# A change to a kernel

A Trainium2 kernel in Tile for eight cores. Each change is traced through the code before it is run; then its result is given, and at the end why.

## The reference

~~~python
import jax, jax.numpy as jnp
from jax import lax
import numpy as np
D_MODEL = 1024
BATCH = 1
SEQ = 1024
DEPTH = 1
PLE_DIM = 256
HG_HEADS = 4
HG_DK = 128
HG_DV = 128
HG_KW = HG_HEADS * HG_DK
HG_VW = HG_HEADS * HG_DV
HG_CHUNK = 64
FOX_HEADS = 8
FOX_DH = 64
FOX_W = FOX_HEADS * FOX_DH
FOX_BLOCK = 128
D_FF = ((-(-8 * D_MODEL // 3) + 255) // 256) * 256
EPS = 1e-6
OFF_HG_Q = 0
OFF_HG_F = OFF_HG_Q + HG_KW
OFF_HG_I = OFF_HG_F + HG_KW
OFF_HG_G = OFF_HG_I + HG_VW
OFF_FOX_Q = OFF_HG_G + HG_VW
OFF_FOX_K = OFF_FOX_Q + FOX_W
OFF_FOX_V = OFF_FOX_K + FOX_W
OFF_FOX_F = OFF_FOX_V + FOX_W
OFF_GATE = OFF_FOX_F + FOX_HEADS
IN_COLS = OFF_GATE + 2 * D_MODEL
kernel_name = "hgrn2_fox_gated_hybrid"
def rms_norm(x, g):
    xf = x.astype(jnp.float32)
    y = xf * lax.rsqrt(jnp.mean(xf * xf, axis=-1, keepdims=True) + EPS)
    return (y * g.astype(jnp.float32)).astype(x.dtype)
def hgrn2_mixer(q, f_logit, i, g, lb, o_gain):
    B, S, _ = q.shape
    f32 = jnp.float32
    qf = jax.nn.silu(q.astype(f32))
    fg = lb + (1.0 - lb) * jax.nn.sigmoid(f_logit.astype(f32))
    kf = 1.0 - fg
    logf = jnp.log(fg)
    vf = i.astype(f32)
    n = S // HG_CHUNK
    def to_chunks(t, d):
        return t.reshape(B, n, HG_CHUNK, HG_HEADS, d).transpose(1, 0, 3, 2, 4)
    qc = to_chunks(qf, HG_DK)
    kc = to_chunks(kf, HG_DK)
    vc = to_chunks(vf, HG_DV)
    bc = jnp.cumsum(to_chunks(logf, HG_DK), axis=3)
    causal = jnp.tril(jnp.ones((HG_CHUNK, HG_CHUNK), dtype=bool))[:, :, None]
    def step(state, xs):
        qt, kt, vt, bt = xs
        inter = jnp.einsum('bhtc,bhcv->bhtv', qt * jnp.exp(bt), state)
        diff = bt[:, :, :, None, :] - bt[:, :, None, :, :]
        decay = jnp.exp(jnp.where(causal, diff, -jnp.inf))
        scores = jnp.einsum('bhtc,bhsc,bhtsc->bhts', qt, kt, decay)
        intra = jnp.einsum('bhts,bhsv->bhtv', scores, vt)
        b_last = bt[:, :, -1:, :]
        new_state = (jnp.exp(b_last[:, :, 0, :])[..., None] * state
                     + jnp.einsum('bhsc,bhsv->bhcv', kt * jnp.exp(b_last - bt), vt))
        return new_state, inter + intra
    s0 = jnp.zeros((B, HG_HEADS, HG_DK, HG_DV), f32)
    _, o = lax.scan(step, s0, (qc, kc, vc, bc))
    o = o.transpose(1, 0, 3, 2, 4).reshape(B, S, HG_HEADS, HG_DV)
    o = rms_norm(o, o_gain).reshape(B, S, HG_VW)
    o = o * jax.nn.silu(g.astype(f32))
    return o.astype(q.dtype)
def forgetting_attention(q, k, v, f_logit, f_bias, q_gain, k_gain):
    B, S, _ = q.shape
    f32 = jnp.float32
    def heads(t):
        return t.reshape(B, S, FOX_HEADS, FOX_DH).transpose(0, 2, 1, 3)
    qh = rms_norm(heads(q), q_gain).astype(f32)
    kh = rms_norm(heads(k), k_gain).astype(f32)
    vh = heads(v)
    logf = jax.nn.log_sigmoid(f_logit.astype(f32) + f_bias.astype(f32))
    c = jnp.cumsum(logf, axis=1).transpose(0, 2, 1)
    scale = FOX_DH ** -0.5
    outs = []
    for blk in range(S // FOX_BLOCK):
        t0 = blk * FOX_BLOCK
        t1 = t0 + FOX_BLOCK
        s = jnp.einsum('bhtd,bhsd->bhts', qh[:, :, t0:t1], kh[:, :, :t1]) * scale
        s = s + c[:, :, t0:t1, None] - c[:, :, None, :t1]
        mask = (t0 + jnp.arange(FOX_BLOCK))[:, None] >= jnp.arange(t1)[None, :]
        s = jnp.where(mask, s, -jnp.inf)
        pr = jax.nn.softmax(s, axis=-1).astype(vh.dtype)
        outs.append(jnp.einsum('bhts,bhsd->bhtd', pr, vh[:, :, :t1]))
    o = jnp.concatenate(outs, axis=2)
    return o.transpose(0, 2, 1, 3).reshape(B, S, FOX_W)
def setup_float32(seed: int = 0) -> dict:
    key = jax.random.key(0)
    ks = jax.random.split(key, 24)
    f32 = jnp.float32
    def w(k, shape, fan_in):
        return jax.random.normal(k, shape, f32) * (fan_in ** -0.5)
    def gain(k, shape):
        return 1.0 + 0.02 * jax.random.normal(k, shape, f32)
    return {
        "x": jax.random.normal(ks[0], (BATCH, SEQ, D_MODEL), f32),
        "p": jax.random.normal(ks[1], (DEPTH, BATCH, SEQ, PLE_DIM), f32),
        "norm_mix_g": gain(ks[2], (DEPTH, D_MODEL)),
        "w_in": w(ks[3], (DEPTH, D_MODEL, IN_COLS), D_MODEL),
        "hg_lb_logits": 0.1 * jax.random.normal(ks[4], (DEPTH + 1, HG_KW), f32),
        "hg_onorm_g": gain(ks[5], (DEPTH, HG_DV)),
        "fox_f_bias": jax.random.uniform(ks[6], (DEPTH, FOX_HEADS), f32, minval=1.0, maxval=4.0),
        "fox_q_norm_g": gain(ks[7], (DEPTH, FOX_DH)),
        "fox_k_norm_g": gain(ks[8], (DEPTH, FOX_DH)),
        "w_branch_a": w(ks[9], (DEPTH, HG_VW, D_MODEL), HG_VW),
        "w_branch_b": w(ks[10], (DEPTH, FOX_W, D_MODEL), FOX_W),
        "w_out": w(ks[11], (DEPTH, D_MODEL, D_MODEL), D_MODEL),
        "norm_ffn_g": gain(ks[12], (DEPTH, D_MODEL)),
        "w_ffn_gate": w(ks[13], (DEPTH, D_MODEL, D_FF), D_MODEL),
        "w_ffn_up": w(ks[14], (DEPTH, D_MODEL, D_FF), D_MODEL),
        "w_ffn_down": w(ks[15], (DEPTH, D_FF, D_MODEL), D_FF),
        "norm_ple_g": gain(ks[16], (DEPTH, D_MODEL)),
        "w_ple_gate": w(ks[17], (DEPTH, D_MODEL, D_MODEL), D_MODEL),
        "w_ple_proj": w(ks[18], (DEPTH, PLE_DIM, D_MODEL), PLE_DIM),
    }
def reference_float32(x, p, norm_mix_g, w_in, hg_lb_logits, hg_onorm_g, fox_f_bias, fox_q_norm_g,
              fox_k_norm_g, w_branch_a, w_branch_b, w_out, norm_ffn_g, w_ffn_gate, w_ffn_up,
              w_ffn_down, norm_ple_g, w_ple_gate, w_ple_proj):
    lower_bounds = jnp.cumsum(jax.nn.softmax(hg_lb_logits.astype(jnp.float32), axis=0), axis=0)
    for layer in range(DEPTH):
        h = rms_norm(x, norm_mix_g[layer])
        z = h @ w_in[layer]
        y_a = hgrn2_mixer(z[..., OFF_HG_Q:OFF_HG_F], z[..., OFF_HG_F:OFF_HG_I],
                          z[..., OFF_HG_I:OFF_HG_G], z[..., OFF_HG_G:OFF_FOX_Q],
                          lower_bounds[layer], hg_onorm_g[layer])
        y_b = forgetting_attention(z[..., OFF_FOX_Q:OFF_FOX_K], z[..., OFF_FOX_K:OFF_FOX_V],
                                   z[..., OFF_FOX_V:OFF_FOX_F], z[..., OFF_FOX_F:OFF_GATE],
                                   fox_f_bias[layer], fox_q_norm_g[layer], fox_k_norm_g[layer])
        gate_a = jax.nn.sigmoid(z[..., OFF_GATE:OFF_GATE + D_MODEL])
        gate_b = jax.nn.sigmoid(z[..., OFF_GATE + D_MODEL:IN_COLS])
        merged = gate_a * (y_a @ w_branch_a[layer]) + gate_b * (y_b @ w_branch_b[layer])
        x = x + merged @ w_out[layer]
        hf = rms_norm(x, norm_ffn_g[layer])
        x = x + (jax.nn.silu(hf @ w_ffn_gate[layer]) * (hf @ w_ffn_up[layer])) @ w_ffn_down[layer]
        hp = rms_norm(x, norm_ple_g[layer])
        x = x + jax.nn.sigmoid(hp @ w_ple_gate[layer]) * (p[layer] @ w_ple_proj[layer])
    return x
_drawn_inputs = setup_float32
def setup_float32(seed=0):
    import zlib
    import numpy as np
    out = dict(_drawn_inputs(seed))
    spreads = {}
    factors = {'norm_mix_g': 5.052,
     'hg_lb_logits': 8.0,
     'hg_onorm_g': 7.57,
     'fox_q_norm_g': 8.0,
     'fox_k_norm_g': 8.0,
     'norm_ffn_g': 14.751,
     'norm_ple_g': 200.0,
     'w_ple_gate': 22.848,
     'p': 8.0,
     'w_ple_proj': 8.0}
    for name, (base, spread) in spreads.items():
        noise = np.random.default_rng([zlib.crc32(name.encode()), seed]).standard_normal(out[name].shape)
        drawn = base * np.exp(spread * noise) if base else spread * noise
        out[name] = __import__('jax').numpy.asarray(drawn.astype(out[name].dtype))
    for name, factor in factors.items():
        out[name] = (out[name] * factor).astype(out[name].dtype)
    return out
def setup_inputs():
    return {k: jnp.asarray(v).astype(jnp.bfloat16) for k, v in setup_float32(0).items()}
def reference(**inputs):
    out = reference_float32(**{k: v.astype(jnp.float32) for k, v in inputs.items()})
    return jax.tree.map(lambda v: v.astype(jnp.bfloat16), out)
~~~

## The kernel

This version passes the check below. Parts that the changes do not touch are left out, as marked.

~~~python
import numpy as np
import ml_dtypes
import concourse.bass as bass
import concourse.tile as tile
from concourse import mybir
from concourse.replica_groups import PhysicalAddress, get_dma_mask_from_physical, logical_to_physical_core_id
BF = mybir.dt.bfloat16
FH = mybir.dt.float16
F32 = mybir.dt.float32
U8 = mybir.dt.uint8
AF = mybir.ActivationFunctionType
ALU = mybir.AluOpType
AX = mybir.AxisListType
EPS = 1e-6
def input_shard_spec():
    return {}
def _tables():
    i = np.arange(128)
    s, t = i[:, None], i[None, :]
    neg = -1e30
    idn = np.eye(128, dtype=np.float32)
    mask_n = np.where(t > s, neg, 0.0)
# ... lines 23 to 32 left out
def kernel(tc, ins, outs):
    nc = tc.nc
    V, S, P, T = nc.vector, nc.scalar, nc.gpsimd, nc.tensor
# ... lines 36 to 40 left out
    D = bass.ds
# ... lines 42 to 46 left out
    with st:
        const = st.enter_context(tc.tile_pool(name="const", bufs=1))
        ring = st.enter_context(tc.tile_pool(name="ring", bufs=10))
        ps = st.enter_context(tc.tile_pool(name="ps", bufs=1, space=bass.MemoryType.PSUM))
        mix = ExitStack()
        mx = mix.enter_context(tc.tile_pool(name="mix", bufs=1, side="right"))
        early = ExitStack()
        ea = early.enter_context(tc.tile_pool(name="early", bufs=1))
        def psm():
            return ps.tile([128, 512], F32, name="m", tag="m", bufs=5)
        def pst(dt=FH):
            return ps.tile([128, 8, 128], dt, name="t", tag="t", bufs=2)
        bfc = const.tile([128, 384], BF, name="bfc")
        fhc = const.tile([128, 128], FH, name="fhc")
        f32c = const.tile([128, 256], F32, name="f32c")
        u8c = const.tile([128, 256], U8, name="u8c")
        halfc = const.tile([128, 1], F32, name="halfc")
        gainr = const.tile([26, 128], BF, name="gainr")
        gain = const.tile([128, 26], F32, name="gain")
        xo = const.tile([128, 1024], BF, name="xo")
        po = const.tile([128, 256], BF, name="po")
        fqg = const.tile([128, 64], BF, name="fqg")
        fkg = const.tile([128, 64], BF, name="fkg")
        gg = const.tile([128, 64], F32, name="gg")
        fb = const.tile([128, 1], BF, name="fb")
        ong = const.tile([128, 128], BF, name="ong")
        idb, idh = bfc[:, 0:128], fhc[:, :]
        nhalf = const.tile([128, 8], F32, name="nhalf")
        zc = const.tile([128, 1], F32, name="zc")
        V.memset(nhalf[:], -0.5)
        V.memset(zc[:], 0.0)
        epsc = const.tile([128, 1], F32, name="epsc")
        V.memset(epsc[:], EPS)
        wraw = ea.tile([128, 8, 706], BF, name="wraw")
        wv = w_in.rearrange("(k p) c -> p k c", p=128)
        V.memset(wraw[:, :, 321:322], 0.0)
        xs = [ea.tile([128, 1024], BF, name="xt", tag="xt", bufs=8) for _ in range(8)]
        def load_x(i):
            base = (half if i < 4 else oth) * 512 + (i % 4) * 128
            nc.sync.dma_start(out=xs[i][:], in_=x[D(base, 128), :])
        def load_w(eng, o, src, n):
            eng.dma_start(out=wraw[:, :, o : o + n], in_=wv[:, :, D(src, n)])
        sp = nc.sync
        S.dma_start(out=bfc[:], in_=bfc_d[:, :])
        load_x(0)
        S.dma_start(out=gainr[0:8, :], in_=ins["norm_mix_g"][0].rearrange("(k p) -> k p", p=128))
        S.dma_start(out=gainr[24:26, :], in_=ins["hg_lb_logits"][:, D(head * 128, 128)])
# ... lines 94 to 114 left out
        pay_a = const.tile([128, 8, 128], FH, name="pay_a")
        pay_b = const.tile([128, 8, 64], FH, name="pay_b")
        rcv_a = const.tile([128, 8, 128], FH, name="rcv_a")
        rcv_b = const.tile([128, 8, 64], FH, name="rcv_b")
        sga = const.tile([128, 2048], FH, name="sga")
        pp = const.tile([128, 1024], FH, name="pp")
        hg = const.tile([128, 8, 128], FH, name="hg")
        P.memset(pay_a[:], 0.0)
        def wtile(pieces, pool=None, after=None):
            t = (pool or ring).tile([128, 8, 512], BF, name="w", tag="w")
            if after is not None:
                P.tensor_copy(t[0:1, 0, 512 - 256 * after.shape[1] : 512 : 256], after)
            for dst, src in pieces(t):
                nc.sync.dma_start(out=dst, in_=src)
            return t
        kp = lambda ap: ap.rearrange("(k p) c -> p k c", p=128)
        def w_gu(n, pool=None, after=None):
            return wtile(lambda t: [(t[:, :, 0:256], kp(ins["w_ffn_gate"][0][:, n * 256 : n * 256 + 256])), (t[:, :, 256:512], kp(ins["w_ffn_up"][0][:, n * 256 : n * 256 + 256]))], pool, after)
        def w_dn(n, pool=None, after=None):
            m = 4 if n < 5 else 2
            return wtile(lambda t: [(t[:].rearrange("p (k a) c -> p k (a c)", a=2)[:, 0:m, :], kp(ins["w_ffn_down"][0][n * 512 : n * 512 + m * 128, :]))], pool, after)
        def w_gate(n):
            return wtile(lambda t: [(t[:], kp(w_in[:, 3592 + n * 512 : 4104 + n * 512]))])
# ... lines 138 to 147 left out
        wgu, wdn = {}, {}
        wgu[0] = w_gu(0)
        V.tensor_copy(fhc[:], bfc[:, 0:128])
        wsc = mx.tile([128, 8, 706], FH, name="wsc")
        def scale_w(a, b, ks=range(8), act=()):
            for k in ks:
                if k in act:
                    S.activation(wsc[:, k, a:b], wraw[:, k, a:b], AF.Copy, scale=gain[:, k : k + 1])
                else:
                    V.tensor_scalar(wsc[:, k, a:b], wraw[:, k, a:b], gain[:, k : k + 1], None, ALU.mult)
        hT = mx.tile([128, 8, 1024], FH, name="hT")
        qx = mx.tile([128, 8, 64], FH, name="qx")
        kx = mx.tile([128, 8, 64], FH, name="kx")
        vv = mx.tile([128, 8, 192], FH, name="vv")
        vf = mx.tile([128, 8, 65], FH, name="vf")
        gs = mx.tile([128, 4, 128], FH, name="gs")
        lgl = mx.tile([128, 8], F32, name="lgl")
        qT = mx.tile([67, 1024], FH, name="qT")
        kT = mx.tile([67, 1024], FH, name="kT")
        ss = mx.tile([128, 8], F32, name="ss")
        rs = mx.tile([128, 8], F32, name="rs")
        rq = mx.tile([128, 8, 2], F32, name="rq")
        def stat(i):
            S.activation(pp[:], xs[i][:], AF.Square, scale=1.0 / 32, accum_out=ss[:, i : i + 1])
            P.tensor_scalar(rs[:, i : i + 1], ss[:, i : i + 1], EPS, None, ALU.add)
            P.tensor_tensor(out=rs[:, i : i + 1], in0=rs[:, i : i + 1], in1=nhalf[:, 0:1], op=ALU.pow)
        def norm_x(i):
            xn = ea.tile([128, 1024], FH, name="xn", tag="xn", bufs=3)
            V.tensor_scalar(xn[:], xs[i][:], rs[:, i : i + 1], None, ALU.mult)
            return xn
        def norm_t(xn):
            tp = pst()
            for k in range(8):
                T.transpose(tp[:, k, :], xn[:, k * 128 : (k + 1) * 128], idh)
            return tp
        def norm_e(i, tp, evac):
            evac(hT[:, :, i * 128 : (i + 1) * 128], tp[:])
        def proj_mm(i, pa=None, a=0, b=321):
            pa = pa or psm()
            for k in range(8):
                T.matmul(pa[:, a:b], hT[:, k, i * 128 : (i + 1) * 128], wsc[:, k, a:b], start=(k == 0), stop=(k == 7))
            return pa
        def proj_sq(i, pa):
            for h in range(2):
                j2 = mx.tile([128, 64], FH, name="j2", tag="j2", bufs=2)
                S.activation(j2[:], pa[:, h * 64 : h * 64 + 64], AF.Square, scale=0.125, accum_out=rq[:, i, h : h + 1])
        def proj_rq(i):
            S.activation(rq[:, i, :], rq[:, i, :], AF.Ln, bias=epsc[:])
            S.activation(rq[:, i, :], rq[:, i, :], AF.Exp, scale=-0.5)
        def proj_v(i, pa):
            S.copy(vv[:, i, :], pa[:, 128:320])
        def proj_lgl(i, pa):
            V.tensor_scalar(lgl[:, i : i + 1], pa[:, 320:321], fb[:], None, ALU.add)
        def proj_qk(i, pa):
            if i < 6:
                proj_lgl(i, pa)
            V.scalar_tensor_tensor(qx[:, i, :], pa[:, 0:64], rq[:, i, 0:1], gg[:], ALU.mult, ALU.mult)
            V.tensor_scalar(kx[:, i, :], pa[:, 64:128], rq[:, i, 1:2], None, ALU.mult)
        def proj_rq_pool(i):
            P.tensor_scalar(rq[:, i, :], rq[:, i, :], EPS, None, ALU.add)
            P.tensor_tensor(out=rq[:, i, :], in0=rq[:, i, :], in1=nhalf[:, 0:2], op=ALU.pow)
        def proj_gs_a(i, pa):
            S.activation(gs[:, i, :], pa[:, 322:450], AF.Sigmoid)
        def proj_gs_m(i, pa):
            V.tensor_tensor(out=gs[:, i, :], in0=gs[:, i, :], in1=pa[:, 322:450], op=ALU.mult)
        kx3 = mx.tile([128, 8, 3], FH, name="kx3")
        lg = mx.tile([128, 8], F32, name="lg")
        la = mx.tile([128, 8], F32, name="la")
        le = mx.tile([128, 8], F32, name="le")
        ncs = mx.tile([128, 8], F32, name="ncs")
        P.memset(kx3[:, :, 0:1], 1.0)
        P.memset(le[:, 0:1], 0.0)
        def c_in():
            V.tensor_copy(lg[:, D(half * 4, 4)], lgl[:, 0:4])
            V.tensor_copy(lg[:, D(oth * 4, 4)], lgl[:, 4:8])
            V.tensor_scalar(la[:], lg[:], -1.0, None, ALU.mult)
            V.tensor_tensor(out=la[:], in0=la[:], in1=lg[:], op=ALU.max)
            V.tensor_scalar(lg[:], lg[:], 0.0, None, ALU.min)
        def c_ls():
            S.activation(la[:], la[:], AF.Exp, scale=-1.0)
            S.activation(la[:], la[:], AF.Ln, bias=1.0)
            V.tensor_tensor(out=lg[:], in0=lg[:], in1=la[:], op=ALU.subtract)
            V.tensor_tensor_scan(le[:, 1:8], lg[:, 0:7], zc[:].to_broadcast([128, 7]), 0.0, ALU.add, ALU.add)
        def c_sum():
            pc = psm()
            T.matmul(pc[:, 0:8], f32c[:, 0:128], lg[:], start=True, stop=False)
            T.matmul(pc[:, 0:8], f32c[:, 128:256], le[:], start=False, stop=True)
            V.tensor_scalar(ncs[:], pc[:, 0:8], -1.0, None, ALU.mult)
            V.tensor_copy(kx3[:, :, 1], ncs[:])
            V.tensor_tensor(out=kx3[:, :, 2], in0=ncs[:], in1=kx3[:, :, 1], op=ALU.subtract)
        def fox_t(lh):
            o = half if lh == 0 else oth
            tp = pst()
            for i in range(4):
                T.transpose(tp[0:64, i, :], qx[:, lh * 4 + i, :], idh)
                T.transpose(tp[0:64, 4 + i, :], kx[:, lh * 4 + i, :], idh)
            V.tensor_copy(qT[0:64, D(o * 512, 512)].rearrange("p (i t) -> p i t", i=4), tp[0:64, 0:4, :])
            V.tensor_copy(kT[0:64, D(o * 512, 512)].rearrange("p (i t) -> p i t", i=4), tp[0:64, 4:8, :])
            P.tensor_copy(vf[:, D(o * 4, 4), 0:64], vv[:, lh * 4 : lh * 4 + 4, 0:64])
        lb = const.tile([128, 2], F32, name="lb")
        ldif = const.tile([128, 1], F32, name="ldif")
        noml = const.tile([128, 1], F32, name="noml")
        Bo = mx.tile([128, 513], F32, name="Bo")
        B2 = mx.tile([128, 513], F32, name="B2")
        ko = mx.tile([128, 512], FH, name="ko")
        ke = mx.tile([128, 512], FH, name="ke")
        sg = mx.tile([128, 512], F32, name="sg")
        sq = mx.tile([128, 512], FH, name="sq")
        qs = mx.tile([128, 512], FH, name="qs")
        qe = mx.tile([128, 512], FH, name="qe")
        qh = sq
        k2 = mx.tile([128, 512], FH, name="k2")
        dec = mx.tile([128, 4], F32, name="dec")
        kn = mx.tile([128, 4, 128], FH, name="kn")
        kn2 = mx.tile([128, 3, 128], FH, name="kn2")
        Ss = [mx.tile([128, 128], F32, name="S%d" % j) for j in range(3)]
        Sb = [mx.tile([128, 128], BF, name="Sb%d" % j) for j in range(4)]
        X = {w: mx.tile([128, 512], FH, name="X%d" % w) for w in (64, 32, 16, 8)}
        qd = mx.tile([128, 512], BF, name="qd")
        kd = mx.tile([128, 512], BF, name="kd")
        zt = mx.tile([128, 128], FH, name="zt")
# ... lines 269 to 273 left out
        def dtile():
            return mx.tile([128, 512], F32, name="d", tag="d", bufs=5)
        def win(ap, w):
            return ap.rearrange("p (n w) -> p n w", w=w)
        Bt = Bo[:, 1:513]
        def diff(eng, w, first):
            d = dtile()
            eng.tensor_tensor(out=win(d[:], w), in0=win(Bt, w), in1=Bo[:, first:513:w].unsqueeze(2).to_broadcast([128, 512 // w, w]) if first else Bo[:, 0:512:w].unsqueeze(2).to_broadcast([128, 512 // w, w]), op=ALU.subtract)
            return d
        def H_in(a):
            pz = psm()
            for k in range(8):
                T.matmul(pz[:], wsc[:, k, a : a + 128], hT[:, k, 0:512], start=(k == 0), stop=(k == 7))
            return pz
        def H_scan():
            S.preload_act_table_set("natural_log_exp_and_others")
            S.activation(Bo[:, 1:513], sg[:], AF.Ln, scale=lb[:, 1:2], bias=lb[:, 0:1])
            V.tensor_tensor_scan(Bo[:, 1:513], Bo[:, 1:513], zc[:].to_broadcast([128, 512]), 0.0, ALU.add, ALU.add)
        def H_inter_q():
            d = diff(P, 128, 0)
            S.activation(qe[:], d[:], AF.Exp)
        def H_inter_k():
            d = diff(P, 128, 128)
            S.activation(k2[:, 0:384], d[:, 0:384], AF.Exp, scale=-1.0)
            P.tensor_tensor(out=k2[:, 0:384], in0=k2[:, 0:384], in1=ko[:, 0:384], op=ALU.mult)
        def H_kv_a():
            tp = pst()
            for j in range(3):
                T.transpose(tp[:, j, :], k2[:, j * 128 : (j + 1) * 128], idh)
            return tp
        def H_kv_a_ev(tp):
            S.copy(kn2[:], tp[:, 0:3, :])
        def H_kv_b():
            skv = psm()
            for j in range(3):
                T.matmul(skv[:, j * 128 : (j + 1) * 128], kn2[:, j, :], vv[:, j, 64:192], start=True, stop=True)
            V.tensor_copy(Ss[0][:], skv[:, 0:128])
            P.tensor_copy(Sb[1][:], Ss[0][:])
            for j in range(2):
                V.scalar_tensor_tensor(Ss[j + 1][:], Ss[j][:], dec[:, j + 1 : j + 2], skv[:, (j + 1) * 128 : (j + 2) * 128], ALU.mult, ALU.add)
                P.tensor_copy(Sb[j + 2][:], Ss[j + 1][:])
        def H_qh():
            S.activation(qh[:], Bt, AF.Exp)
            P.tensor_tensor(out=qh[:], in0=qh[:], in1=qs[:], op=ALU.mult)
        def H_level(w, eng, mul=V):
            H_level_exp(w, diff(eng, 2 * w, w), mul)
        def H_level_exp(w, d, mul):
            e3 = win(X[w][:], 2 * w)
            S.activation(e3[:, :, 0:w], win(d[:], 2 * w)[:, :, 0:w], AF.Exp, scale=-1.0)
            S.activation(e3[:, :, w : 2 * w], win(d[:], 2 * w)[:, :, w : 2 * w], AF.Exp)
            mul.tensor_tensor(out=e3[:, :, 0:w], in0=e3[:, :, 0:w], in1=win(ko[:], 2 * w)[:, :, 0:w], op=ALU.mult)
            mul.tensor_tensor(out=e3[:, :, w : 2 * w], in0=e3[:, :, w : 2 * w], in1=win(qs[:], 2 * w)[:, :, w : 2 * w], op=ALU.mult)
        def H_diag_exp(d):
            S.activation(qd[:], d[:], AF.Exp)
            S.activation(kd[:], d[:], AF.Exp, scale=-1.0)
        def gate_mm(n, k0, k1, pz=None):
            if pz is None:
                pz = ps.tile([128, 512], F32, name="g", tag="g", bufs=1)
            for k in range(k0, k1):
                T.matmul(pz[:], hg[:, k, :], wgate[n][:, k, :], start=(k == 0), stop=(k == 7))
            return pz
        def gate(n):
            pz = gate_mm(n, 0, 8)
            S.copy(sga[:, n * 512 : n * 512 + 512], pz[:])
        poT = const.tile([128, 2, 128], BF, name="poT")
        def p_proj_a():
            tp = pst(BF)
            for k in range(2):
                T.transpose(tp[:, k, :], po[:, k * 128 : k * 128 + 128], idb)
            S.copy(poT[:], tp[:, 0:2, :])
        def p_proj_b(n):
            wppv = wpp[:].rearrange("p a b -> p (a b)")
            pz = psm()
            for k in range(2):
                T.matmul(pz[:], poT[:, k, :], wppv[:, k * 1024 + n * 512 : k * 1024 + n * 512 + 512], start=(k == 0), stop=(k == 1))
            return pz
        def p_proj_c(n, pz):
            S.activation(pp[:, n * 512 : n * 512 + 512], pz[:], AF.Copy, scale=0.5)
        ET = mybir.EngineType
        order = tc.manual_schedule(engines={ET.PE, ET.DVE, ET.Activation, ET.Pool})
        order.__enter__()
        S.preload_act_table_set("sigmoid_and_others")
        gps = pst(BF)
        T.transpose(gps[:, 0, 0:8], gainr[0:8, :], bfc[0:8, 0:8])
        V.tensor_copy(gain[:, 0:8], gps[:, 0, 0:8])
        stat(0)
        tp = norm_t(norm_x(0))
# ... lines 361 to 364 left out
        tp = norm_t(norm_x(1))
        stat(2)
        V.tensor_tensor(out=gg[:], in0=fqg[:], in1=fkg[:], op=ALU.mult)
        V.tensor_scalar(gg[:], gg[:], 0.125, None, ALU.mult)
        pa0 = proj_mm(0)
        norm_e(1, tp, V.tensor_copy)
# ... lines 371 to 373 left out
        tp = norm_t(xn2)
# ... lines 375 to 380 left out
        tp = norm_t(xn3)
# ... lines 382 to 393 left out
        tp = norm_t(xn4)
# ... lines 395 to 397 left out
        proj_qk(1, pa1)
        scale_w(578, 706)
        proj_sq(2, pa2)
        proj_rq_pool(2)
        proj_v(2, pa2)
        proj_gs_a(2, pa2)
        norm_e(4, tp, V.tensor_copy)
        pa3 = proj_mm(3, b=450)
        stat(6)
        xn5 = norm_x(5)
        proj_qk(2, pa2)
        proj_gs_m(2, pa2)
        stat(7)
        pzf = H_in(578)
        scale_w(450, 578)
        proj_sq(3, pa3)
        proj_rq_pool(3)
        proj_v(3, pa3)
        proj_gs_a(3, pa3)
        tp = norm_t(xn5)
        xn6 = norm_x(6)
        gps = ps.tile([128, 26], BF, name="gg", tag="g", bufs=1)
        T.transpose(gps[:], gainr[:], bfc[0:26, 0:26])
        V.tensor_copy(gain[:, 8:26], gps[:, 8:26])
        V.tensor_tensor(out=ldif[:], in0=gain[:, 24:25], in1=gain[:, 25:26], op=ALU.subtract)
        S.activation(lb[:, 0:1], ldif[:], AF.Sigmoid)
        S.activation(lb[:, 1:2], ldif[:], AF.Sigmoid, scale=-1.0)
        V.tensor_scalar(noml[:], lb[:, 1:2], -1.0, None, ALU.mult)
        S.activation(sg[:], pzf[:], AF.Sigmoid)
        norm_e(5, tp, V.tensor_copy)
        proj_qk(3, pa3)
        proj_gs_m(3, pa3)
        pzq = H_in(450)
        xn7 = norm_x(7)
        V.tensor_scalar(ko[:], sg[:], noml[:], lb[:, 1:2], ALU.mult, ALU.add)
        P.tensor_tensor(out=gs[:], in0=gs[:], in1=ong[:].unsqueeze(1).to_broadcast([128, 4, 128]), op=ALU.mult)
        V.tensor_tensor(out=hg[:], in0=hT[:, :, D(head * 128, 128)], in1=gain[:, 0:8].unsqueeze(2).to_broadcast([128, 8, 128]), op=ALU.mult)
        tp = norm_t(xn6)
        norm_e(6, tp, V.tensor_copy)
        pa = proj_mm(4)
        S.activation(sq[:], pzq[:], AF.Sigmoid)
        tp = norm_t(xn7)
        norm_e(7, tp, V.tensor_copy)
        H_scan()
        V.tensor_tensor(out=qs[:], in0=sq[:], in1=pzq[:], op=ALU.mult)
        fox_t(0)
        dq, dk, d64, d16 = diff(P, 128, 0), diff(P, 128, 128), diff(P, 128, 64), diff(P, 32, 16)
        proj_sq(4, pa)
        proj_rq(4)
# ... lines 447 to 458 left out
        proj_v(6, pa6)
        S.activation(k2[:, 0:384], dk[:, 0:384], AF.Exp, scale=-1.0)
        P.tensor_tensor(out=k2[:, 0:384], in0=k2[:, 0:384], in1=ko[:, 0:384], op=ALU.mult)
        V.tensor_tensor(out=qe[:], in0=qe[:], in1=qs[:], op=ALU.mult)
# ... lines 463 to 472 left out
        V.tensor_tensor(out=dec[:], in0=Bo[:, 128:513:128], in1=Bo[:, 0:512:128], op=ALU.subtract)
# ... lines 474 to 477 left out
        ringb = st.enter_context(tc.tile_pool(name="ringb", bufs=3, reuse_waits="tile"))
        lt = mix.enter_context(tc.tile_pool(name="late", bufs=1, side="right", reuse_waits="tile"))
        wgu[1] = w_gu(1)
        wdn[0] = w_dn(0)
        wgu[2] = w_gu(2, ringb)
        sc = lt.tile([128, 512], FH, name="sc")
        def H_scores_a():
            pA = psm()
            T.matmul(pA[:], zt[:], qs[:], start=True, stop=False, skip_group_check=True)
            for j in range(4):
                for w in (64, 32, 16):
                    for i in range(64 // w):
                        a = 2 * w * i
                        kk = j * 128 + a
                        T.matmul(pA[a : a + w, kk + w : kk + 2 * w], X[w][:, kk : kk + w], X[w][:, kk + w : kk + 2 * w], start=False, stop=True, skip_group_check=True)
            S.copy(sc[:], pA[:])
        def H_scores_d(l, r):
            pX = psm()
            for j in range(4):
                c = slice(j * 128, (j + 1) * 128)
                T.matmul(pX[:, c], l[:, c], r[:, c], start=True, stop=True)
            return pX
        def H_merge(k, pX):
            v4 = lambda ap: ap.rearrange("p (j t) -> p j t", j=4)
            V.copy_predicated(v4(sc[:]), u8c[:, 128 * k : 128 * k + 128].unsqueeze(1).to_broadcast([128, 4, 128]), v4(pX[:]))
        ya = k2
        def H_out_mm():
            po_ = ps.tile([128, 512], F32, name="g", tag="g", bufs=1)
            for j in range(4):
                c = slice(j * 128, (j + 1) * 128)
                T.matmul(po_[:, c], sc[:, c], vv[:, j, 64:192], start=True, stop=False)
                if j:
                    T.matmul(po_[:, c], qe[:, c], Sb[j][:], start=False, stop=False)
                T.matmul(po_[:, c], qh[:, c], Sb[0][:], start=False, stop=True)
            return po_
        def H_out_sq(po_):
            sso = lt.tile([128, 4], F32, name="sso")
            for j in range(4):
                junk = lt.tile([128, 128], FH, name="junk", tag="junk", bufs=2)
                S.activation(junk[:, 0:128], po_[:, j * 128 : (j + 1) * 128], AF.Square, scale=128 ** -0.5, accum_out=sso[:, j : j + 1])
            S.activation(sso[:], sso[:], AF.Ln, bias=epsc[:])
            S.activation(sso[:], sso[:], AF.Exp, scale=-0.5)
            return sso
        def H_fin(po_, sso):
            tp = pst()
            for j in range(4):
                c = slice(j * 128, (j + 1) * 128)
                V.scalar_tensor_tensor(ya[:, c], po_[:, c], sso[:, j : j + 1], gs[:, j, :], ALU.mult, ALU.mult)
                T.transpose(tp[:, j, :], ya[:, j * 128 : (j + 1) * 128], idh)
            V.tensor_copy(pay_a[:, D(half * 4, 4), :], tp[:, 0:4, :])
        mm = lt.tile([128, 8, 2], F32, name="mm")
        nm = lt.tile([128, 8], FH, name="nm")
        def F_max(i, b):
            n = (i + 1) * 128
            c0, c1 = b * 512, min(n, b * 512 + 512)
            last = c1 == n
            sp_ = psm()
            T.matmul(sp_[:, 0 : c1 - c0], qT[:, i * 128 : n], kT[:, c0:c1], start=True, stop=not last)
            if last:
                T.matmul(sp_[:, c1 - c0 - 128 : c1 - c0], idb, bfc[:, 128:256], start=False, stop=True)
            V.reduce_max(mm[:, i, b : b + 1], sp_[:, 0 : c1 - c0], AX.X)
        def F_neg(h):
            s4 = slice(h * 4, h * 4 + 4)
            if h:
                V.tensor_tensor(out=mm[:, s4, 0], in0=mm[:, s4, 0], in1=mm[:, s4, 1], op=ALU.max)
            V.tensor_scalar(nm[:, s4], mm[:, s4, 0], -1.0, None, ALU.mult)
        def F_mrow(h):
            tp = pst()
            for i in range(4):
                T.transpose(tp[64:65, i, :], nm[:, h * 4 + i : h * 4 + i + 1], idh)
            V.tensor_copy(qT[64:65, h * 512 : h * 512 + 512].rearrange("p (i t) -> p i t", i=4), tp[64:65, 0:4, :])
        pT = [lt.tile([128, 1024 - 128 * j], FH, name="pT%d" % j) for j in range(8)]
        def F_exp(h, j):
            t0, t1 = max(j * 128, h * 512), h * 512 + 512
            sp_ = psm()
            dg = t0 == j * 128
            T.matmul(sp_[:, 0 : t1 - t0], kT[:, j * 128 : j * 128 + 128], qT[:, t0:t1], start=True, stop=not dg)
            if dg:
                T.matmul(sp_[:, 0:128], idb, bfc[:, 256:384], start=False, stop=True)
            S.activation(pT[j][:, t0 - j * 128 : t1 - j * 128], sp_[:, 0 : t1 - t0], AF.Exp)
        def F_pv(i):
            ov = psm()
            for j in range(i + 1):
                T.matmul(ov[:, 0:65], pT[j][:, (i - j) * 128 : (i - j + 1) * 128], vf[:, j, :], start=(j == 0), stop=(j == i))
            rd = lt.tile([128, 1], F32, name="rd", tag="rd", bufs=3)
            V.reciprocal(rd[:], ov[:, 64:65])
            V.tensor_scalar(pay_b[:, i, :], ov[:, 0:64], rd[:], None, ALU.mult)
        xch = tc.collective(replica_groups=[list(range(8))], shared_outs=[rcv_a[:], rcv_b[:]], sems=2)
        cc = xch.__enter__()
        e2 = sg
        e2b = lt.tile([128, 512], FH, name="e2b")
        pf = psm()
        for k in range(8):
            T.matmul(pf[:], wsc[:, k, 578:706], hT[:, k, 512:1024], start=(k == 0), stop=(k == 7))
        proj_qk(7, pa)
        V.tensor_scalar(dd[:], dd[:], 80.0, -80.0, ALU.min, ALU.max)
        H_kv_a_ev(H_kv_a())
        pz0 = gate_mm(0, 0, 2)
        c_sum()
        fox_t(1)
        S.activation(e2[:], pf[:], AF.Abs)
        S.activation(e2[:], e2[:], AF.Exp, scale=-1.0)
        S.activation(e2[:], e2[:], AF.Ln, bias=1.0)
        tp = pst()
        for i in range(8):
            T.transpose(tp[64:67, i, :], kx3[:, i, :], idh)
        for h in range(2):
            V.tensor_copy(kT[64:67, h * 512 : h * 512 + 512].rearrange("p (i t) -> p i t", i=4), tp[64:67, 4 * h : 4 * h + 4])
        gate_mm(0, 2, 5, pz0)
        F_max(0, 0)
        F_max(1, 0)
        gate_mm(0, 5, 8, pz0)
        F_max(2, 0)
        F_max(3, 0)
        H_level_exp(32, d32, P)
        S.copy(sga[:, 0:512], pz0[:])
        H_level_exp(16, d16, P)
        pz1 = gate_mm(1, 0, 2)
        F_neg(0)
        V.scalar_tensor_tensor(e2[:], pf[:], 0.0, e2[:], ALU.min, ALU.subtract)
        F_max(4, 0)
        S.activation(e2[:], e2[:], AF.Exp)
        S.activation(B2[:, 0:512], e2[:], AF.Ln, scale=lb[:, 1:2], bias=lb[:, 0:1])
        gate_mm(1, 2, 4, pz1)
        F_mrow(0)
        F_max(4, 1)
        F_max(5, 0)
        gate_mm(1, 4, 8, pz1)
        P.tensor_scalar(ke[:], e2[:], noml[:], lb[:, 1:2], ALU.mult, ALU.add)
        H_level_exp(8, d8, P)
        F_max(5, 1)
        V.tensor_tensor_scan(B2[:, 0:512], B2[:, 0:512], zc[:].to_broadcast([128, 512]), 0.0, ALU.add, ALU.add)
        H_diag_exp(dd)
        S.copy(sga[:, 512:1024], pz1[:])
        pz2 = ps.tile([128, 512], F32, name="t2", tag="t", bufs=2)
        gate_mm(2, 0, 3, pz2)
        F_max(6, 0)
        H_kv_b()
        H_scores_a()
        F_max(6, 1)
        S.activation(e2b[:], B2[:, 0:512], AF.Exp, scale=-1.0, bias=B2[:, 511:512])
        gate_mm(2, 3, 5, pz2)
        F_max(7, 0)
        P.tensor_tensor(out=qd[:], in0=qd[:], in1=qs[:], op=ALU.mult)
# ... lines 622 to 629 left out
        H_merge(0, pB)
        gate_mm(2, 5, 8, pz2)
        F_mrow(1)
        F_exp(0, 2)
        F_exp(0, 3)
        S.copy(sga[:, 1024:1536], pz2[:])
        pC = H_scores_d(kd, qd)
        V.tensor_tensor(out=ke[:], in0=ke[:], in1=e2b[:], op=ALU.mult)
        H_merge(1, pC)
        F_exp(1, 0)
        F_exp(1, 1)
        tp = pst()
        for j in range(4):
            T.transpose(tp[:, j, :], ke[:, j * 128 : (j + 1) * 128], idh)
        V.tensor_copy(kn[:], tp[:, 0:4, :])
        F_exp(1, 2)
        sp = psm()
        for j in range(4):
            T.matmul(sp[:, 0:128], kn[:, j, :], vv[:, 4 + j, 64:192], start=(j == 0), stop=(j == 3))
        V.tensor_scalar(Sb[0][:], sp[:, 0:128], halfc[:], None, ALU.mult)
        F_exp(1, 3)
        po_ = H_out_mm()
        for i in range(2):
            F_pv(i)
        sso = H_out_sq(po_)
        for j in range(4, 8):
            F_exp(1, j)
        p_proj_a()
        H_fin(po_, sso)
        cc.remote_dma_broadcast_einops(rcv_a[:], pay_a[:], remote_sem=cc.sems[0], rearrange="R p S f -> S p R f")
        for i in range(2, 8):
            F_pv(i)
        cc.remote_dma_broadcast_einops(rcv_b[:], pay_b[:], remote_sem=cc.sems[1], rearrange="R p S f -> S p R f")
        wgu[3] = w_gu(3, ringb, pay_b[0:1, 7, 0:1])
        wdn[1] = w_dn(1, ringb, pay_b[0:1, 7, 0:2])
        tc.keep_in_program_order(S.preload_act_table_set("silu_and_others"))
        S.activation(sga[:, 0:1536], sga[:, 0:1536], AF.Tanh, scale=0.5)
        pz3 = gate_mm(3, 0, 8, psm())
        S.activation(sga[:, 1536:2048], pz3[:], AF.Tanh, scale=0.5)
        cc.wait_inc(cc.sems[0], 16, acquire=[rcv_a[:]])
        cc.wait_inc(cc.sems[1], 16, acquire=[rcv_b[:]])
        xch.__exit__(None, None, None)
        mix.close()
        dn = st.enter_context(tc.tile_pool(name="dense", bufs=1, side="right", reuse_waits="tile"))
        ring2 = st.enter_context(tc.tile_pool(name="ring2", bufs=4, side="right", reuse_waits="tile"))
        wgu[4] = w_gu(4, None, rcv_b[0:1, 0, 0:2])
        wgu[5] = w_gu(5)
        wdn[2] = w_dn(2)
        wgu[6] = w_gu(6, ring2)
        wgu[7] = w_gu(7, ring2)
        wdn[3] = w_dn(3, ring2)
        wgu[8] = w_gu(8, ring2)
        wgu[9] = w_gu(9)
        wdn[4] = w_dn(4)
        wgu[10] = w_gu(10)
        wdn[5] = w_dn(5)
        wple = [wtile(lambda t, n=n: [(t[:], kp(ins["w_ple_gate"][0][:, n * 512 : n * 512 + 512]))]) for n in range(2)]
        yT = dn.tile([128, 8, 128], FH, name="yT")
        def get_a():
            V.tensor_copy(yT[:, 0:4, :], rcv_a[:, D(half * 4, 4), :])
        def get_b():
            tp = pst()
            for a in range(4):
                T.transpose(tp[:, a, :], rcv_b[:, 2 * a : 2 * a + 2, :].rearrange("p h d -> p (h d)"), idh)
            S.copy(yT[:, 4:8, :], tp[:, 0:4, :])
        mg = dn.tile([128, 1024], FH, name="mg")
        mt = [dn.tile([128, 512], FH, name="mt%d" % n) for n in range(4)]
        def branch(b, n):
            wb = wbr[b][:].rearrange("p (k a) c -> p k (a c)", a=2)
            pu = psm()
            for k in range(4):
                T.matmul(pu[:], yT[:, 4 * b + k, :], wb[:, k, n * 512 : n * 512 + 512], start=(k == 0), stop=(k == 3))
            return pu
        def gated(b, n, pu):
            o = b * 1024 + n * 512
            V.scalar_tensor_tensor(mt[2 * b + n][:], sga[:, o : o + 512], 1.0, pu[:], ALU.add, ALU.mult)
        get_a()
        pua = [branch(0, 0), branch(0, 1)]
# ... lines 708 to 712 left out
        for n in range(2):
            gated(1, n, pub[n])
            V.tensor_tensor(out=mg[:, n * 512 : n * 512 + 512], in0=mt[n][:], in1=mt[2 + n][:], op=ALU.add)
        mgT = dn.tile([128, 8, 128], FH, name="mgT")
        def flip(src, hh):
            tp = pst()
            for k in range(4):
                T.transpose(tp[:, k, :], src[:, (hh * 4 + k) * 128 : (hh * 4 + k + 1) * 128], idh)
            return tp
        pz1 = [psm(), psm()]
        def w_out_mm(kh, n):
            for k in range(kh * 4, kh * 4 + 4):
                T.matmul(pz1[n][:], mgT[:, k, :], wout[n][:, k, :], start=(k == 0), stop=(k == 7))
        tp = flip(mg, 0)
        S.copy(mgT[:, 0:4, :], tp[:, 0:4, :])
        pe1 = p_proj_b(1)
        p_proj_c(0, pe0)
        p_proj_c(1, pe1)
        tp = flip(mg, 1)
# ... lines 732 to 734 left out
        x1 = dn.tile([128, 1024], FH, name="x1")
        hfT = dn.tile([128, 8, 128], BF, name="hfT")
        def x1_half(n):
            c = slice(n * 512, n * 512 + 512)
            V.scalar_tensor_tensor(x1[:, c], pz1[n][:], 0.5, xo[:, c], ALU.mult, ALU.add)
        def hf_half(n, tp):
            V.tensor_tensor(out=hfT[:, 4 * n : 4 * n + 4, :], in0=tp[:, 0:4, :], in1=gain[:, 8 + 4 * n : 12 + 4 * n].unsqueeze(2).to_broadcast([128, 4, 128]), op=ALU.mult)
        def gu_mm(n, pz, k0, k1):
            for k in range(k0, k1):
                T.matmul(pz[:], hfT[:, k, :], wgu[n][:, k, :], start=(k == 0), stop=(k == 7))
        x1_half(0)
        w_out_mm(0, 1)
        hf_half(0, flip(x1, 0))
        w_out_mm(1, 1)
        x1_half(1)
        pg = [psm(), psm()]
        gu_mm(0, pg[0], 0, 4)
        tp = flip(x1, 1)
        hf_half(1, tp)
        gu_mm(1, pg[1], 0, 4)
        def rstd_of(xf, name, f=1.0, parts=2):
            s_ = dn.tile([128, 2], F32, name=name)
            r_ = dn.tile([128, 1], F32, name=name + "r")
            j_ = dn.tile([128, 1024], FH, name="junk2", tag="junk2", bufs=1)
            w = 1024 // parts
            for n in range(parts):
                S.activation(j_[:, n * w : n * w + w], xf[:, n * w : n * w + w], AF.Square, scale=f / 32, accum_out=s_[:, n : n + 1])
            if parts == 2:
                P.tensor_scalar(r_[:], s_[:, 0:1], s_[:, 1:2], EPS * f * f, ALU.add, ALU.add)
            else:
                P.tensor_scalar(r_[:], s_[:, 0:1], EPS * f * f, None, ALU.add)
            P.tensor_tensor(out=r_[:], in0=r_[:], in1=nhalf[:, 0:1], op=ALU.pow)
            return r_
        r1 = rstd_of(x1, "r1", parts=1)
        hid = dn.tile([128, 2816], BF, name="hid")
        hidT = dn.tile([128, 22, 128], BF, name="hidT")
        pd = [psm(), psm()]
        def down(m, cols=(0, 1)):
            wv_ = wdn[m][:].rearrange("p (k a) c -> p k (a c)", a=2)
            for k in range(m * 4, min(22, m * 4 + 4)):
                for n in cols:
                    T.matmul(pd[n][:], hidT[:, k, :], wv_[:, k % 4, n * 512 : n * 512 + 512], start=(k == 0), stop=(k == 21))
        def hid_t(n):
            tp = pst(BF)
            for q in range(2):
                T.transpose(tp[:, q, :], hid[:, n * 256 + q * 128 : n * 256 + q * 128 + 128], idb)
            V.tensor_copy(hidT[:, 2 * n : 2 * n + 2, :], tp[:, 0:2, :])
        def scale_ple(j):
            for k in range(8):
                o, i, g = wple[j][:].bitcast(FH)[:, k, :], wple[j][:, k, :], gain[:, 16 + k : 17 + k]
                if k < 5:
                    V.tensor_scalar(o, i, g, None, ALU.mult)
                else:
                    S.activation(o, i, AF.Copy, scale=g)
        for n in range(11):
            pz = pg[n] if n < 2 else psm()
            gu_mm(n, pz, 4 if n < 2 else 0, 8)
            if n == 2:
                hid_t(0)
            if n >= 2:
                hid_t(n - 1)
            sl = dn.tile([128, 256], F32, name="sl", tag="sl", bufs=3)
            S.activation(sl[:], pz[:, 0:256], AF.Silu, scale=r1[:])
            V.scalar_tensor_tensor(hid[:, n * 256 : n * 256 + 256], pz[:, 256:512], r1[:], sl[:], ALU.mult, ALU.mult)
            if n in (3, 5, 7):
                down((n - 3) // 2)
        x2 = dn.tile([128, 1024], FH, name="x2")
        hpT = dn.tile([128, 8, 128], FH, name="hpT")
        def x2_half(n):
            c = slice(n * 512, n * 512 + 512)
            V.tensor_tensor(out=x2[:, c], in0=pd[n][:], in1=x1[:, c], op=ALU.add)
        def hp_half(n):
            tp = pst()
            for k in range(4):
                T.transpose(tp[:, k, :], x2[:, (n * 4 + k) * 128 : (n * 4 + k + 1) * 128], idh)
            if n:
                V.tensor_copy(hpT[:, 4:8, :], tp[:, 0:4, :])
            else:
                S.copy(hpT[:, 0:4, :], tp[:, 0:4, :])
        pq = {}
        def ple_mm(n, k0, k1):
            if k0 == 0:
                pq[n] = psm()
            for k in range(k0, k1):
                T.matmul(pq[n][:, 0:256], hpT[:, k, :], wple[n // 2][:].bitcast(FH)[:, k, (n % 2) * 256 : (n % 2) * 256 + 256], start=(k == 0), stop=(k == 7))
        down(3, (0,))
        hid_t(10)
        scale_ple(0)
        down(4, (0,))
        down(5, (0,))
        x2_half(0)
        down(3, (1,))
        s2 = dn.tile([128, 3], F32, name="s2")
        s3 = dn.tile([128, 1], F32, name="s3")
        r2 = dn.tile([128, 1], F32, name="r2")
        j2_ = dn.tile([128, 1024], FH, name="junk3")
        def sq2(n, a, b):
            S.activation(j2_[:, a:b], x2[:, a:b], AF.Square, scale=1.0 / 16, accum_out=s2[:, n : n + 1])
        sq2(0, 0, 512)
        scale_ple(1)
        V.tensor_scalar(s3[:], s2[:, 0:1], EPS * 4, None, ALU.add)
        down(4, (1,))
        hp_half(0)
        down(5, (1,))
        for n in range(2):
            c = slice(n * 256, n * 256 + 256)
            c1 = slice(512 + n * 256, 768 + n * 256)
            V.tensor_tensor(out=x2[:, c1], in0=pd[1][:, c], in1=x1[:, c1], op=ALU.add)
            sq2(1 + n, 512 + n * 256, 768 + n * 256)
        ple_mm(0, 0, 4)
        hp_half(1)
        V.scalar_tensor_tensor(r2[:], s2[:, 1:2], s2[:, 2:3], s3[:], ALU.add, ALU.add)
        P.tensor_tensor(out=r2[:], in0=r2[:], in1=nhalf[:, 0:1], op=ALU.pow)
        ple_mm(1, 0, 4)
        def eight(mask):
            out_mask = 0
            while out_mask.bit_count() < 8:
                out_mask |= mask & -mask
                mask &= mask - 1
            return out_mask
        oo = dn.tile([128, 1024], BF, name="oo")
        og = [ring.tile([128, 8, 512], BF, name="w", tag="w") for n in range(2)]
        ogq = [og[n // 2][:, :, (n % 2) * 256 : (n % 2) * 256 + 256] for n in range(4)]
        with tc.collective(replica_groups=[list(range(8))], shared_outs=[og[0][:], og[1][:]], sems=4) as cc:
            for n in range(4):
                c = slice(n * 256, n * 256 + 256)
                ple_mm(n, 4 if n < 2 else 0, 8)
                pz = pq[n]
                sl = dn.tile([128, 256], FH, name="sl2", tag="sl2", bufs=4)
                S.activation(sl[:], pz[:, 0:256], AF.Tanh, scale=r2[:])
                V.scalar_tensor_tensor(sl[:], sl[:], 1.0, pp[:, c], ALU.add, ALU.mult)
                V.tensor_tensor(out=oo[:, c], in0=sl[:], in1=x2[:, c], op=ALU.add)
            order.__exit__(None, None, None)
            for arm in tc.SwitchCoreId([mybir.EngineType.Pool]):
                rank = arm.logical % 8
# ... lines 870 to 873 left out
                for n in range(4):
                    if rank:
                        cc.remote_dma(ogq[n][:, rank, :], oo[:, n * 256 : n * 256 + 256], remote_sem=cc.sems[n], pid=to.pnc, routing_id=to.rid, dma_engine_mask=mask)
                    else:
                        cc.wait_inc(cc.sems[n], 56, acquire=[ogq[n]])
        ov = out[0].rearrange("(r p) f -> p r f", p=128)
        with tc.If(pid == 0):
            nc.sync.dma_start(out=ov[:, 0, 0:512], in_=oo[:, 0:512])
            S.dma_start(out=ov[:, 0, 512:1024], in_=oo[:, 512:1024])
            for n in range(4):
                c = slice(n * 256, n * 256 + 256)
                (nc.sync if n % 2 == 0 else S).dma_start(out=ov[:, 1:8, c], in_=ogq[n][:, 1:8, :])
~~~

## The check

Each version is built for the chip and then run in the instruction-level simulator with its race detector on. The run must end, and the outputs must be finite and agree with the reference within bounds. A version can fail by a data race, a semaphore race, a deadlock, NaN or inf, wrong values, a read of memory that it has not written, or a refusal by the build. The simulator fills memory that was never written with NaN and refuses most reads of bytes that still belong to an earlier tile. Tile gives a tile its slot at its first write; tiles of one tag take their slots in the order in which the code first writes them, while other ready work may be reordered; a deadlock over slots is found when the kernel is built.

## Change 1, to the kernel above

~~~diff
--- before.py
+++ after.py
@@ -655,16 +655,17 @@
         for j in range(4, 8):
             F_exp(1, j)
         p_proj_a()
+        pz3 = gate_mm(3, 0, 6, psm())
         H_fin(po_, sso)
         cc.remote_dma_broadcast_einops(rcv_a[:], pay_a[:], remote_sem=cc.sems[0], rearrange="R p S f -> S p R f")
         for i in range(2, 8):
             F_pv(i)
         cc.remote_dma_broadcast_einops(rcv_b[:], pay_b[:], remote_sem=cc.sems[1], rearrange="R p S f -> S p R f")
-        wgu[3] = w_gu(3, ringb, pay_b[0:1, 7, 0:1])
+        wgu[3] = w_gu(3, ringb, pay_b[0:1, 6, 0:2])
         wdn[1] = w_dn(1, ringb, pay_b[0:1, 7, 0:2])
         tc.keep_in_program_order(S.preload_act_table_set("silu_and_others"))
         S.activation(sga[:, 0:1536], sga[:, 0:1536], AF.Tanh, scale=0.5)
-        pz3 = gate_mm(3, 0, 8, psm())
+        gate_mm(3, 6, 8, pz3)
         S.activation(sga[:, 1536:2048], pz3[:], AF.Tanh, scale=0.5)
         cc.wait_inc(cc.sems[0], 16, acquire=[rcv_a[:]])
         cc.wait_inc(cc.sems[1], 16, acquire=[rcv_b[:]])
@@ -780,12 +781,8 @@
                 T.transpose(tp[:, q, :], hid[:, n * 256 + q * 128 : n * 256 + q * 128 + 128], idb)
             V.tensor_copy(hidT[:, 2 * n : 2 * n + 2, :], tp[:, 0:2, :])
         def scale_ple(j):
-            for k in range(8):
-                o, i, g = wple[j][:].bitcast(FH)[:, k, :], wple[j][:, k, :], gain[:, 16 + k : 17 + k]
-                if k < 5:
-                    V.tensor_scalar(o, i, g, None, ALU.mult)
-                else:
-                    S.activation(o, i, AF.Copy, scale=g)
+            for k in range(4, 8):
+                V.tensor_scalar(wple[j][:].bitcast(FH)[:, k, :], wple[j][:, k, :], gain[:, 16 + k : 17 + k], None, ALU.mult)
         for n in range(11):
             pz = pg[n] if n < 2 else psm()
             gu_mm(n, pz, 4 if n < 2 else 0, 8)
@@ -810,13 +807,13 @@
             if n:
                 V.tensor_copy(hpT[:, 4:8, :], tp[:, 0:4, :])
             else:
-                S.copy(hpT[:, 0:4, :], tp[:, 0:4, :])
+                V.tensor_tensor(out=hpT[:, 0:4, :], in0=tp[:, 0:4, :], in1=gain[:, 16:20].unsqueeze(2).to_broadcast([128, 4, 128]), op=ALU.mult)
         pq = {}
         def ple_mm(n, k0, k1):
             if k0 == 0:
                 pq[n] = psm()
             for k in range(k0, k1):
-                T.matmul(pq[n][:, 0:256], hpT[:, k, :], wple[n // 2][:].bitcast(FH)[:, k, (n % 2) * 256 : (n % 2) * 256 + 256], start=(k == 0), stop=(k == 7))
+                T.matmul(pq[n][:, 0:256], hpT[:, k, :], (wple[n // 2][:].bitcast(FH) if k >= 4 else wple[n // 2][:])[:, k, (n % 2) * 256 : (n % 2) * 256 + 256], start=(k == 0), stop=(k == 7))
         down(3, (0,))
         hid_t(10)
         scale_ple(0)
~~~

### Trace

1. The diff, in order:
 - `pz3 = gate_mm(3, 0, 6, psm())` now stands before `H_fin`. It takes one `m` bank (tag of 5) and holds it over `F_pv(2..7)`.
 - The `after` operand of `wgu[3]` becomes `pay_b[0:1, 6, 0:2]`, two elements. This touches tile `w` of pool `ringb` on Pool.
 - The old `gate_mm(3, 0, 8, psm())` becomes `gate_mm(3, 6, 8, pz3)`.
 - `scale_ple` covers only k = 4..7, all on `V`. Slices 0..3 of `wple[j]` stay raw bf16, and the ScalarE copies disappear.
 - `hp_half(0)` replaces `S.copy` with a `V.tensor_tensor` multiply by `gain[:, 16:20]` into `hpT[:, 0:4, :]`.
 - `ple_mm` reads `wple` as bf16 for k < 4 and as fp16 for k >= 4.

2. Bank count of the early group. Can holding `pz3` starve `F_pv`? `F_pv(2)` to `F_pv(7)` take six `m` tiles while `pz3` stays open until `S.activation(sga[:, 1536:2048], pz3[:], ...)`. With one slot pinned, four remain, and each `ov` is freed by its `V.reciprocal` and `V.tensor_scalar`, neither of which needs `pz3`. Strict rotation would return to the pinned slot on the fifth later tile. The printed passing code pins `pd[0]` and `pd[1]` from `down(0)` at n = 3 until `x2_half`, while n = 4..10 take seven more `m` tiles from five slots. So slots come from whatever is free. The four `F_exp(1, 4..7)` tiles before it are freed by `Exp` activations already queued ahead. No cycle appears.

3. Accumulation of `pz3`. k = 0 carries `start`, k = 1..5 neither flag, then k = 6 and k = 7 with `stop`. `F_pv` starts and `H_fin` transposes come between. The Trainium skill's PSUM page says a starting matmul clears bits over the 2 KiB bank that holds its output only. `psm()` is [128, 512] fp32, exactly one bank, and `pst` tiles are other banks, so the partial sum survives. Eight terms are added, each once.

4. Operands of the early group. `hg` is written by `V.tensor_tensor(out=hg[:], ...)` long before. `wgate[3]` comes from lines left out; the part of its load that is not printed cannot depend on anything between the new and old places, because only `H_fin`, the broadcasts and `F_pv` stand there and none of them releases a `ring` tile. `sga[:, 1536:2048]` is still written only after k = 7.

5. The `wgu[3]` gate. `after.shape[1]` goes from 1 to 2, so the slice goes from `t[0:1, 0, 256:512:256]` (column 256) to `t[0:1, 0, 0:512:256]` (columns 0 and 256). Source and destination are both [1, 2], the form `wdn[1]` already has. Does a stray value remain? Column 0 is overwritten by the gate DMA (`0:256`) and column 256 by the up DMA (`256:512`); both overlap the copy, so Tile orders both behind it. `pay_b[:, 6, :]` is written by `F_pv(6)`, before this line, and never rewritten. Pool reads and writes SBUF only. The order of first writes in `ringb` stays wgu[2], wgu[3], wdn[1].

6. Weight dtypes in `ple_mm`. For k < 4 the operands are `hpT` (fp16) and raw `wple` (bf16). Is a mix of the two legal? `gate_mm` multiplies `hg` (fp16) by `wgate` (bf16) and builds, so the mix is accepted. For k >= 4 the bytes were rewritten in place as fp16 by `scale_ple`, and the read uses the fp16 view. k = 3 is bf16 and unscaled, k = 4 is fp16 and scaled: the split matches `range(4, 8)`. `scale_ple(0)` and `scale_ple(1)` both precede the first matmul with k >= 4 in code order, and Tile tracks the write and read of the same bytes.

7. Gain algebra. `hpT[:, k, :]` holds features k*128..k*128+127 on partitions. Column 16+k of `gain` was the factor that multiplied weight slice k. `gain[:, 16:20]` therefore fits k = 0..3, and slices 4..7 of `hpT` are copied unscaled to meet scaled weights. The sum is mathematically unchanged and no gain is applied twice. Operands: one PSUM input, one SBUF input with a broadcast, the same form as `hf_half`, which DVE accepts.

8. Range of the new product. `hf_half` writes `hfT`, a BF tile; `hp_half(0)` now writes `hpT`, declared `dn.tile([128, 8, 128], FH, ...)`. Does x2 times the gain fit fp16, whose largest finite value is 65504? The gain: `norm_ple_g` is 1 + 0.02 normal, times 200, so about 200. `x2` enters unnormalised: `r2` is applied only in the `Tanh` scale. So the limit on |x2| is about 65504 / 200 = 327.

9. Size of x2. `norm_ffn_g` has factor 14.751, and the gate and up weights have deviation 1/32 over 1024 inputs, so gate and up values have deviation about 14.75. `silu` keeps roughly the positive half, rms near 14.75 / 1.414 = 10.4. `hid` has rms near 10.4 * 14.75 = 154. `w_ffn_down` has deviation 2816^-0.5 over 2816 terms, so `pd` has deviation near 154, and `x2 = pd + x1` at least about that. This fits fp16 as stored, and so does the old scaled weight: 22.848 / 32 * 200 is about 143.

10. Count of overflows. 327 / 154 is 2.1 deviations, so around 3 per cent of entries exceed it. Each token has 512 features in k = 0..3, giving roughly 17 overflowing entries per token. Is the estimate close enough to be wrong? Even with x2 at half that size the bound is 4.2 deviations, and 128 * 512 entries per core would still give one or two overflows on each core. The margin is ample.

11. What follows. An fp16 conversion past 65504 gives infinity. In `ple_mm(0, 0, 4)` a token with infinite entries of both signs against raw weights of both signs sums +inf and -inf, which is NaN in `pq`; a single one gives inf. `Tanh` passes NaN on, and `sl`, `oo` and the output carry it. The Trainium skill does not state whether VectorE saturates this conversion; with saturation the result would be finite and clipped, a smaller error.

12. Remaining places. Dropping ScalarE work in `scale_ple` removes only those writes; `s3` still reads `s2[:, 0:1]` after `sq2(0, 0, 512)`. `V.tensor_tensor` in `hp_half(0)` follows the `T.transpose` through the tile dependency. `gain[:, 16:20]` is filled by `V.tensor_copy(gain[:, 8:26], gps[:, 8:26])`, early. No order is lost.

13. Weighing. The PSUM, ring and dtype moves all close. The one fault is the factor of 200 moved from the weights to unnormalised activations stored in fp16, met on any schedule because it depends on data alone. The forecast is infinities in `hpT`, then NaN in the gate logits; finite wrong values would be second if the conversion saturated.

Verdict before the run: it produces NaN or inf (chance of passing: 7 in 100).

### Result

The version produced NaN or inf.

~~~text
concourse.bass_interp.WorkerFailure: Worker process crashed during simulation: 1 (exit code 1), 2 (exit code 1), 3 (exit code 1), 4 (exit code 1), 5 (exit code 1), 6 (exit code 1), 7 (exit code 1), 8 (exit code 1)
Worker 1 raised bass_rust.NonfiniteError: the PE array's copy of I-1506's weights has 553 nonfinite elements, 3.375244140625%
(The other workers' errors are in this exception's `raised`, and on stderr.)
~~~

## Trying a fix

Steps 8 to 11 found it. The stationary operand of I-1506 is a `hpT[:, k, :]` slice with k < 4: 553 of 128 * 128 elements are 3.375 per cent, matching step 10. Smaller gains on both paths, undone in `r2`, supply the missing range.

~~~diff
--- before.py
+++ after.py
@@ -420,4 +420,5 @@
         T.transpose(gps[:], gainr[:], bfc[0:26, 0:26])
         V.tensor_copy(gain[:, 8:26], gps[:, 8:26])
+        V.tensor_scalar(gain[:, 16:24], gain[:, 16:24], 1.0 / 64, None, ALU.mult)
         V.tensor_tensor(out=ldif[:], in0=gain[:, 24:25], in1=gain[:, 25:26], op=ALU.subtract)
         S.activation(lb[:, 0:1], ldif[:], AF.Sigmoid)
@@ -843,4 +844,5 @@
         V.scalar_tensor_tensor(r2[:], s2[:, 1:2], s2[:, 2:3], s3[:], ALU.add, ALU.add)
         P.tensor_tensor(out=r2[:], in0=r2[:], in1=nhalf[:, 0:1], op=ALU.pow)
+        P.tensor_scalar(r2[:], r2[:], 64.0, None, ALU.mult)
         ple_mm(1, 0, 4)
         def eight(mask):
~~~

With gains near 3.1, `hpT` has deviation near 480 and overflows only past |x2| of about 20900. Scaled weights are near 2.2. All eight slices carry the same 1/64, and `r2` restores it exactly before `Tanh`. Both additions are in place on engines that already produce these values, and no tile is added. The remaining risks are a left-out reader of gain columns 16 to 23 and a later fault hidden by the crash; both look unlikely. Chance of passing: 90 in 100.

The patched version passed the check.

The run confirms that the smaller gains and the factor on `r2` together cure the overflow under this check; it tests neither line alone, and the patched version was not run on a chip. All of change 1 stays. The patch gives up nothing of it, but adds one small VectorE and one small Pool instruction. That no left-out line reads gain columns 16 to 23 was a guess, which the pass supports. The message names no tile: that I-1506 reads `hpT` is inferred from the share of nonfinite elements and borne out by the cure.

## Why change 1 failed

The deciding rule is the range of fp16, applied to numbers in the code: a product is rounded to the destination's dtype when it is stored, so a later `r2` in the scale of the `Tanh` cannot bring back what did not fit in `hpT`. In the passing kernel the gain multiplied the weights, and `hpT` held plain x2.

A chip would be harmed too: the code asks fp16 to hold values it cannot, and infinity or a clipped value is wrong either way (not run).

The trace in hindsight. Steps 8 to 10 decided it, and they hold on a recount. Step 2 is wrong in a detail: only `pd[0]` is released by `x2_half`, while `pd[1]` stays until the two later adds into `x2`; its conclusion is unharmed. Step 4 is wrong that only `H_fin`, the broadcasts and `F_pv` stand between the two places: the `wgu[3]` and `wdn[1]` loads, the table preload and the first `Tanh` stand there too. The loads take `ringb` tiles and none of these lines releases a `ring` tile, so its conclusion is unharmed; it rests in part on left-out lines for `wgate[3]`. Step 11 left open whether the conversion saturates; the simulator's nonfinite elements settle that for the simulator, not for a chip. The error stops at the matmul's weights, before the gate logits of step 13. The other moves, `pz3` and the `wgu[3]` gate, are also in the patched version, which passed, so the conclusions of the trace on them stand.

To carry over. When a gain is moved from weights to activations that are not yet normalised, multiply the gain by the largest activation to be expected, several times its estimated spread, and compare with the largest value of the destination dtype, fp16 here at 65504. One spread is not enough: 200 * 154 is about 30800, which fits, and yet about 3 per cent of the entries overflowed. If a scale is folded in to fit, check that every term of the sum carries it and that it is undone exactly once: after the power directly, or before it by scaling the statistic and its epsilon by the square.
